# A change to a kernel

A Trainium2 kernel in raw Bass. Each change is traced through the code before it is run; then its result is given, and at the end why.

## The inputs

From the reference program:

~~~python
D_MODEL = 2048
BATCH = 1
SEQ = 256
DEPTH = 1
GRID_W = 64
MIX_WIDTH = D_MODEL
NA_WIDTH = D_MODEL // 4
NA_HEAD_DIM = 64
NA_HEADS = NA_WIDTH // NA_HEAD_DIM
NA_WIN_ROWS = 8
NA_WIN_COLS = 16
RW_WIDTH = 3 * D_MODEL // 8
RW_HEAD_DIM = 64
RW_HEADS = RW_WIDTH // RW_HEAD_DIM
DECAY_LORA = 64
ICLR_LORA = 64
GATE_LORA = 128
RET_WIDTH = MIX_WIDTH - NA_WIDTH - RW_WIDTH
RET_HEAD_DIM = 128
RET_HEADS = RET_WIDTH // RET_HEAD_DIM
RET_CHUNK = 128
NA_IN_COLS = 3 * NA_WIDTH
RW_IN_COLS = 3 * RW_WIDTH + 2 * DECAY_LORA + 2 * ICLR_LORA + GATE_LORA
RET_IN_COLS = 4 * RET_WIDTH
IN_COLS = NA_IN_COLS + RW_IN_COLS + RET_IN_COLS
D_FF = 4 * D_MODEL
NORM_EPS = 1e-6
LNX_EPS = 64e-5
kernel_name = 'hybrid_natten_rwkv7_retention_encoder'
_drawn_inputs = setup_inputs
def setup_inputs(seed: int = 0) -> dict:
    key = jax.random.key(seed)
    ks = jax.random.split(key, 24)
    f32 = jnp.float32
    def nrm(k, shape, scale):
        return jax.random.normal(k, shape, f32) * scale
    def gain(k, shape, base=1.0):
        return base + 0.05 * jax.random.normal(k, shape, f32)
    return {
        'x': nrm(ks[0], (BATCH, SEQ, D_MODEL), 1.0),
        'pre_mix_g': gain(ks[1], (DEPTH, D_MODEL)),
        'w_in': nrm(ks[2], (DEPTH, D_MODEL, IN_COLS), D_MODEL ** -0.5),
        'na_rpb': nrm(ks[3], (DEPTH, NA_HEADS, 2 * NA_WIN_ROWS - 1, 2 * NA_WIN_COLS - 1), 0.5),
        'rw_mu_prev': jax.random.uniform(ks[4], (DEPTH, RW_IN_COLS), f32, 0.0, 0.5),
        'rw_mu_next': jax.random.uniform(ks[5], (DEPTH, RW_IN_COLS), f32, 0.0, 0.5),
        'rw_w0': jax.random.uniform(ks[6], (DEPTH, 2, RW_WIDTH), f32, -4.0, 1.0),
        'rw_w2': nrm(ks[7], (DEPTH, 2, DECAY_LORA, RW_WIDTH), 0.5 * DECAY_LORA ** -0.5),
        'rw_a0': nrm(ks[8], (DEPTH, 2, RW_WIDTH), 0.5),
        'rw_a2': nrm(ks[9], (DEPTH, 2, ICLR_LORA, RW_WIDTH), 0.5 * ICLR_LORA ** -0.5),
        'rw_k_k': gain(ks[10], (DEPTH, RW_WIDTH), 0.85),
        'rw_k_a': gain(ks[11], (DEPTH, RW_WIDTH), 1.0),
        'rw_r_k': nrm(ks[12], (DEPTH, RW_HEADS, RW_HEAD_DIM), 0.1),
        'rw_g2': nrm(ks[13], (DEPTH, GATE_LORA, RW_WIDTH), GATE_LORA ** -0.5),
        'rw_lnx_g': gain(ks[14], (DEPTH, RW_WIDTH)),
        'rw_lnx_b': nrm(ks[15], (DEPTH, RW_WIDTH), 0.02),
        'w_out': nrm(ks[16], (DEPTH, MIX_WIDTH, D_MODEL), MIX_WIDTH ** -0.5),
        'post_mix_g': gain(ks[17], (DEPTH, D_MODEL)),
        'pre_mlp_g': gain(ks[18], (DEPTH, D_MODEL)),
        'w_up': nrm(ks[19], (DEPTH, D_MODEL, D_FF), D_MODEL ** -0.5),
        'w_down': nrm(ks[20], (DEPTH, D_FF, D_MODEL), D_FF ** -0.5),
        'post_mlp_g': gain(ks[21], (DEPTH, D_MODEL)),
    }
def setup_inputs(seed=0):
    import zlib
    import numpy as np
    out = dict(_drawn_inputs(seed))
    spreads = {}
    factors = {'rw_w2': 2.84, 'rw_k_k': 4.04, 'rw_lnx_b': 5.356}
    for name, (base, spread) in spreads.items():
        noise = np.random.default_rng([zlib.crc32(name.encode()), seed]).standard_normal(out[name].shape)
        drawn = base * np.exp(spread * noise) if base else spread * noise
        out[name] = __import__('jax').numpy.asarray(drawn.astype(out[name].dtype))
    for name, factor in factors.items():
        out[name] = (out[name] * factor).astype(out[name].dtype)
    return out
~~~

## The kernel

This version passes the check below. Parts that the changes do not touch are left out, as marked.

~~~python
from contextlib import ExitStack
import math
import numpy as np
import concourse.bass as bass
from concourse import mybir
ALU = mybir.AluOpType
ACT = mybir.ActivationFunctionType
F32 = mybir.dt.float32
F32R = mybir.dt.float32r
AX_X = mybir.AxisListType.X
P = 128
T = 256
TT = T // P
D = 2048
KT = D // P
NA_W, RW_W, RET_W = D // 4, 3 * D // 8, 3 * D // 8
NA_HEADS, NA_HD = NA_W // 64, 64
GRID_W, ROWS, WIN = 64, T // 64, 16
NA_T, RW_CT, RET_CT = 3 * NA_W // P, RW_W // P, RET_W // P
RW_T = 3 * RW_CT + 3
RET_T = 4 * RET_CT
NR_T = NA_T + RET_T
W_IN_T = NR_T + RW_T
FF = 4 * D
FF_T = FF // P
C = 64
# ... lines 27 to 30 left out
HALF = 1024
HALF_KT = KT // 2
RAW = 4
SPLIT = 3
U_RING = 4
OUT_H = 2 * W_IN_T
UP_H = OUT_H + 2 * KT
# ... lines 38 to 43 left out
RW_GROUPS, NR_GROUPS, UP_GROUPS = (RW_T + 1) // 2, NR_T // 2, FF_T // 2
GROUPS = RW_GROUPS + NR_GROUPS
GROUP_OF = {ct: n // 2 for n, ct in enumerate(RW_ORDER)}
def group_tiles(g):
    if g < RW_GROUPS:
        return list(range(2 * g, min(2 * g + 2, RW_T)))
    return [RW_T + 2 * (g - RW_GROUPS), RW_T + 2 * (g - RW_GROUPS) + 1]
def group_of_tile(n):
    return n // 2 if n < RW_T else RW_GROUPS + (n - RW_T) // 2
def column_of_tile(n):
    if n < RW_T:
        return NA_T + RW_ORDER[n]
    return n - RW_T if n - RW_T < NA_T else n
DEPTHS = KT * W_IN_T
# ... lines 58 to 72 stand in the diff
VEC = {}
_at = 0
for _n, _w in (("g1", KT), ("g2", KT), ("mup", RW_T), ("mun", RW_T), ("w0", 2 * RW_CT), ("a0", 2 * RW_CT),
               ("kk", RW_CT), ("ka", RW_CT), ("rk", RW_CT), ("lg", RW_CT), ("lb", RW_CT)):
# ... lines 77 to 80 left out
    table, at = {}, 0
# ... lines 82 to 87 left out
def constants():
# ... lines 89 to 91 left out
        dst, (lo, hi) = (c, CST[name]) if name in CST else (late, LATE[name])
# ... lines 93 to 96 left out
    turn = np.zeros((P, P), np.float32)
# ... lines 98 to 133 left out
def layer(nc, x, pre_mix_g, w_in, na_rpb, rw_mu_prev, rw_mu_next, rw_w0, rw_w2, rw_a0, rw_a2, rw_k_k, rw_k_a,
          rw_r_k, rw_g2, rw_lnx_g, rw_lnx_b, w_out, post_mix_g, pre_mlp_g, w_up, w_down, post_mlp_g,
          cst_d, late_d, decay_d, out):
    with ExitStack() as ctx:
# ... lines 138 to 144 left out
        act_hi = sb("act_hi", [P, KT, T], F32R)
        act_lo = sb("act_lo", [P, KT, T], F32R)
# ... lines 147 to 149 left out
        small = sb("small", [P, 256])
# ... lines 151 to 153 left out
        bank = [psum[:, b] for b in range(8)]
# ... lines 155 to 161 left out
        ident, ones = const("ident"), const("ones")
# ... lines 163 to 166 left out
        def cut(at, *shape):
            n = int(np.prod(shape))
            assert at + n <= ARENA, (at, n)
            v = arena[:, at:at + n]
            names = "abcd"[:len(shape)]
            if len(shape) == 1:
                return v
            return v.rearrange(f"p ({' '.join(names)}) -> p {' '.join(names)}",
                               **{k: s for k, s in zip(names[1:], shape[1:])})
# ... lines 176 to 179 left out
        NR_MAIN, X1, X2 = 4864, 11008, 14592
# ... lines 181 to 212 left out
        for q, at in enumerate((Q0, Q1)):
# ... lines 214 to 225 left out
        y_rw = cut(Q1, RW_CT, T)
# ... lines 227 to 240 left out
        na_q, na_k, na_v = (lambda i: nr(i)), (lambda i: nr(NA_T // 3 + i)), (lambda i: nr(2 * NA_T // 3 + i))
        ret_q, ret_k, ret_v = (lambda i: nr(NA_T + i)), (lambda i: nr(NA_T + RET_CT + i)), (lambda i: nr(NA_T + 2 * RET_CT + i))
        ret_g = cut(nr_at(NA_T + 3 * RET_CT), RET_CT, T)
# ... lines 244 to 246 left out
        W_ = Q1 + 1536
        v_na = cut(W_, TT, NA_W)
        sx = cut(W_ + 1024, 2, TT, T)
        pts = cut(W_ + 2048, 2, TT, TT, P)
        qk = cut(W_ + 3072, 2, T)
        qk_cos = cut(W_ + 3584, 2, T)
        yq = cut(W_ + 4096, TT, P)
        q_s = cut(W_ + 4352, T)
        sts = cut(BK, TT, T)
        junk = cut(BK + 512, TT, P)
        v_tok = cut(BK + 768, TT, P)
# ... lines 258 to 263 stand in the diff
        relu_t = cut(22528, 2, 512)
        o_sb = cut(0, TT, D)
        y_sb = cut(0, TT, D)
        square_out = cut(8192, 2, TT, 2, HALF)
        eps = small[:, 240:241]
        s = {n: sem(n) for n in (
# ... lines 270 to 272 left out
            "hi_half", "lo_half", "gemm_half", "bank_free", "pad_free", "zs_ready",
            "lora_done", "lora_free", "wd_ready", "quarter_done", "kk_sqd", "kk_summed", "kk_root", "kk_ready",
            "cum_ready", "exp_ready", "kb_ready", "bonus_in", "kd_scaled", "kd_ready", "kd_summed", "v_copied", "tilde_ready", "again_ready", "bm_done",
            "bkt_done", "vb_done", "bm_ready", "bkt_ready", "v_taken", "bonus_out", "query_ready", "zd_ready", "zt_ready", "zt_first", "p0_low", "p0_high",
            "p1_done", "v_part", "p1_ready", "q_done", "z_ready", "gy_done", "g_low", "g_high", "u_done", "u_low", "u_high",
# ... lines 278 to 287 stand in the diff
        block = ctx.enter_context(nc.Block())
        def link(eng, counter, name, ins):
            counter[0] += 1
            ins.then_inc(s[name], 1)
            eng.wait_ge(s[name], counter[0])
# ... lines 293 to 297 left out
        def stage_a(gap, feed, tilde, products, level, chunk, starts, closing=(), tail=()):
            def turn(t):
                p = t % 2
                steps = [step for n in range(NC) for step in chunk(t - 1, 1 - p, n)] if t else [nothing] * 3 * NC
                early, between, behind = [()] * 5, [()] * 5, [()] * 5
                if t < RW_CT - 1:
                    square, root, lora_first, lora_second, norm = feed(t + 1)
                    tl = tilde(t + 1, 1 - p)
                    early = [(root,), (), (norm, lora_first), (lora_second,), (tl[0],)]
                    between = [(), (), (), (), (tl[3],)]
                    behind = [(), (), (), tl[1:3], tl[4:6]]
                    square()
                else:
                    behind[4] = closing[0:2]
                products(t, p, steps[:5], early)
                for n in range(len(LEVELS)):
                    level(t, p, n, steps[5 + 2 * n:7 + 2 * n], between[n], behind[n])
# ... lines 315 to 324 left out
            for n in range(NC):
# ... lines 326 to 332 left out
                run(tail[n:n + 1])
                gap()
        PE_STARTS = {15: "root", 19: "lora_first", 22: "lora_second"}
        STARTS = {12: "square", 18: "root", 20: "norm", 21: "lora_first", 24: "lora_second", 26: "sums_0", 29: "keys_0",
# ... lines 337 to 350 stand in the diff
            return view.rearrange("p (c t) -> p c t", t=C)
        @block.sync
        def _(sp):
            for t in range(TT):
                sp.dma_start(x_in[:, t], x[0, t * P:(t + 1) * P]).then_inc(s[("x_in", "x_in_next")[t]], 16)
            sp.dma_start(ident, cst_d[:, 0:P]).then_inc(s["ident_in"], 16)
            w_in_v = w_in[0].rearrange("(k p) c -> p k c", p=P)
            w_up_v = w_up[0].rearrange("(k p) c -> p k c", p=P)
            w_out_v = w_out[0].rearrange("(k p) c -> p k c", p=P)
            w_down_v = w_down[0].rearrange("(k p) c -> p k c", p=P)
# ... lines 361 to 367 stand in the diff
                return view[:, j * HALF_KT:(j + 1) * HALF_KT, col * P:(col + 1) * P]
            def fetch(h):
                if h >= RAW:
                    sp.wait_ge(s["lo_half"], h - RAW + 1)
                src = source(h)
                dst = raw[:, h % RAW, :]
                if len(src.shape) == 3:
                    dst = dst.rearrange("p (k c) -> p k c", k=HALF_KT)
                sp.dma_start(dst, src).then_inc(raw_in[h % RAW], 16)
            fetch(0)
            fetch(1)
            sp.dma_start(cst[:, P:CST_N], cst_d[:, P:CST_N]).then_inc(s["consts_in"], 16)
            for h in range(2, BIAS_H):
                fetch(h)
            sp.wait_ge(s["tilde_ready"], 2 * RW_CT)
            sp.wait_ge(s["query_ready"], 2 * RW_CT)
            sp.wait_ge(s["y_done"], NC * (RW_CT - 1))
            for i in range(ROWS):
                half = GRID_W * (i % 2)
                for r in range(ROWS):
                    src = bass.AP(tensor=na_rpb.tensor, offset=(r - i + 7) * 31 + WIN - 1 - (GRID_W - 1),
                                  ap=[[1, GRID_W], [15 * 31, NA_HEADS], [1, GRID_W]])
                    dst = bias[half:half + GRID_W, :, i // 2, r * GRID_W:(r + 1) * GRID_W]
                    sp.dma_start(dst, src).then_inc(s["bias_in"], 16)
            sp.dma_start(table, late_d).then_inc(s["table_in"], 16)
# ... lines 393 to 400 stand in the diff
                fetch(h)
            sp.wait_ge(s["x1_ready"], 2 * TT)
            sp.dma_start(gains, post_mlp_g.broadcast_to([P, D])).then_inc(s["gain_in"], 16)
            for h in range(UP_H + KT, END_H):
                fetch(h)
            for t in range(TT):
                for j in range(2):
                    cols = slice(j * HALF, (j + 1) * HALF)
                    sp.wait_ge(s["o_ready"], 2 * t + j + 1)
                    sp.dma_start(out[0, t * P:(t + 1) * P, cols], o_sb[:, t, cols]).then_inc(s["out_written"], 16)
            sp.wait_ge(s["out_written"], 16 * 2 * TT)
        @block.gpsimd
        def _(pool):
            for _ in range(2):
                pool.sem_inc(s["relu_free"], 1)
            pool.wait_ge(s["h_lo"], KT)
# ... lines 417 to 420 left out
            def tilde(t, p):
# ... lines 422 to 425 left out
                def first():
# ... lines 427 to 490 left out
            pool.wait_ge(s["table_in"], 16)
            win = late_const("win").unsqueeze(1).broadcast_to([P, TT * ROWS, GRID_W])
# ... lines 493 to 501 stand in the diff
            for q in range(UP_GROUPS):
                pool.wait_ge(s["bank_free"], GROUPS + q + 1)
# ... lines 504 to 506 left out
        def _(dve):
# ... lines 508 to 513 left out
            for t in range(TT):
                dve.wait_ge(s["sq_done"], t + 1)
                dve.reciprocal(small[:, 6 + t:7 + t], small[:, 4 + t:5 + t]).then_inc(s["rs_done"], 1)
                dve.wait_ge(s["rs_done"], t + 1)
                for j in range(2):
                    cols = slice(j * HALF, (j + 1) * HALF)
                    dve.tensor_scalar(x_n[:, t, cols], x_in[:, t, cols], small[:, 6 + t:7 + t], None, ALU.mult).then_inc(
# ... lines 521 to 534 left out
            def lo(h):
                dve.wait_ge(s["hi_half"], h + 1)
                if h >= SPLIT:
                    dve.wait_ge(s["gemm_half"], h - SPLIT + 1)
                dve.tensor_tensor(w_lo[:, h % SPLIT], raw[:, h % RAW], w_hi[:, h % SPLIT].bitcast(F32),
                                  ALU.subtract).then_inc(s["lo_half"], 1)
# ... lines 541 to 543 left out
            def shift(g):
                tiles = group_tiles(g)
                dve.wait_ge(s["bank_free"], g + 1)
# ... lines 547 to 557 left out
            at = {"gap": 0, "lo": 1, "shift": 0}
            def gap():
                done = DONE[at["gap"]]
                while at["shift"] < RW_GROUPS and KT * (group_tiles(at["shift"])[-1] + 1) + SHIFT_LAG <= done:
                    shift(at["shift"])
                    at["shift"] += 1
                while at["lo"] < OUT_H and (at["gap"] == LAST_GAP or HALF_KT * (at["lo"] - SPLIT + 1) + LO_LAG <= done):
                    lo(at["lo"])
                    at["lo"] += 1
                at["gap"] += 1
            def crossed(dst, src, name):
                half = slice(NC, 2 * NC)
                for e in range(2):
                    h, o = slice(e * C, e * C + C), slice((1 - e) * C, (2 - e) * C)
                    last = dve.transpose(dst[o, half].rearrange("p n t -> p (n t)"),
                                         src[h, half].rearrange("p n t -> p (n t)"))
                last.then_inc(s[name], 1)
            def transposed(dst, src, d, name):
                half = slice(d * NC, (d + 1) * NC)
                dve.transpose(dst[:, half].rearrange("p n t -> p (n t)"), src[:, half].rearrange("p n t -> p (n t)")).then_inc(
# ... lines 578 to 670 left out
            def level(t, p, n, steps, between, behind):
                def take_p(d):
                    half = slice(d * NC, (d + 1) * NC)
                    dve.wait_ge(s["p1_done"], 10 * t + (2 * n + d + 1))
                    dve.tensor_tensor(p1s[:, half], bank[4 + d][:, 0:T].rearrange("p (n t) -> p n t", t=C),
                                      off[:, n + 1].unsqueeze(1).broadcast_to([P, NC, C]),
                                      ALU.mult).then_inc(s["p1_ready"], 1)
# ... lines 678 to 733 left out
                    dve.tensor_tensor(y_i[C:P, order], gy[0][C:P], y_i[C:P, order], ALU.add).then_inc(s["y_added"], 1)
# ... lines 735 to 745 left out
                    dve.wait_ge(s["y_added"], 2 * tiles.stop)
# ... lines 747 to 766 left out
            for t in range(RW_CT):
                dve.wait_ge(s["yt_done"], t // 2 + 1)
                nxt(dve.tensor_scalar(y_rw[:, t], yt_bank[t // 2][:, (t % 2) * T:(t % 2 + 1) * T],
                                      vect("lg")[:, t:t + 1], vect("lb")[:, t:t + 1], ALU.mult, ALU.add))
            nxt(dve.tensor_tensor(y_rw, y_rw, zr, ALU.add))
            dve.wait_ge(s["gate_ready"], 3)
            dve.tensor_tensor(y_rw, y_rw, gate, ALU.mult).then_inc(s["y_rw_ready"], 1)
# ... lines 774 to 787 stand in the diff
                top = small[:, 160:164]
                dve.tensor_reduce(top.rearrange("p (e t) -> p e t", e=2), scores, AX_X, ALU.max).then_inc(
# ... lines 790 to 799 stand in the diff
                sin2 = late_const("sin").unsqueeze(1).broadcast_to([P, 2, T])
                dve.tensor_tensor(qk, bank[0].rearrange("p (a t) -> p a t", a=2), sin2, ALU.mult).then_inc(
# ... lines 802 to 852 stand in the diff
                return psum[:, 4 * t + 2 * j:4 * t + 2 * j + 2].rearrange("p b n -> p (b n)")
            def gained(stage, t):
                rs = small[:, 200 + 16 * stage + t:201 + 16 * stage + t]
                count = TT * stage + t + 1
                dve.wait_ge(s["yss_done"], 2 * count - 1)
                dve.tensor_tensor(y_sb[:, t, 0:HALF], out_half(t, 0), gains[:, 0:HALF], ALU.mult)
                dve.wait_ge(s["yss_done"], 2 * count)
                nxt(dve.tensor_tensor(y_sb[:, t, HALF:D], out_half(t, 1), gains[:, HALF:D], ALU.mult))
                dve.wait_ge(s["yroot_done"], count)
                dve.reciprocal(rs, rs).then_inc(s["yrs_done"], 1)
                dve.wait_ge(s["yrs_done"], count)
# ... lines 864 to 868 left out
            def scale_h(t):
                rs = small[:, 232 + t:233 + t]
                dve.wait_ge(s["hroot_done"], t + 1)
                dve.reciprocal(rs, rs).then_inc(s["hrs_done"], 1)
                dve.wait_ge(s["hrs_done"], t + 1)
# ... lines 874 to 907 left out
        def _(act):
# ... lines 909 to 928 left out
            def hi(h):
                raw_landed(act, h)
                if h >= SPLIT:
                    act.wait_ge(s["gemm_half"], h - SPLIT + 1)
                act.activation(w_hi[:, h % SPLIT], raw[:, h % RAW], ACT.Copy).then_inc(s["hi_half"], 1)
# ... lines 934 to 939 left out
                act.wait_ge(s["gemm_half"], 2 * (tiles[-1] + 1))
# ... lines 941 to 947 left out
            def to_nr(g):
                tiles = group_tiles(g)
                j = tiles[0] - RW_T
                act.wait_ge(s["gemm_half"], 2 * (tiles[-1] + 1))
                if j + 1 >= ZPAD_TILE:
                    act.wait_ge(s["pad_free"], 2 + RW_GROUPS)
# ... lines 954 to 962 left out
                act.activation(cut(nr_at(j), 2 * T), bank[6 + g % 2], ACT.Copy).then_inc(s["bank_free"], 1)
            at = {"gap": 0, "hi": 1, "drain": 0}
            def drain_until(depth):
                while at["drain"] < GROUPS and KT * (group_tiles(at["drain"])[-1] + 1) <= depth:
                    if at["drain"] < RW_GROUPS:
                        to_zs(at["drain"])
                    else:
                        to_nr(at["drain"])
                    at["drain"] += 1
            def drain_rest():
                drain_until(DEPTHS)
            def gap():
                done = DONE[at["gap"]]
                drain_until(done - DRAIN_LAG)
                while at["hi"] < OUT_H and (at["gap"] == LAST_GAP or HALF_KT * (at["hi"] - SPLIT + 1) + HI_LAG <= done):
                    hi(at["hi"])
                    at["hi"] += 1
                at["gap"] += 1
            def feed(t):
                def square():
                    act.wait_ge(s["pad_free"], 3 + GROUP_OF[K_(t)])
                    act.wait_ge(s["kk_summed"], t)
                    act.activation(kk_sq, zk[:, t], ACT.Square, scale=vect("kk")[:, t:t + 1]).then_inc(s["kk_sqd"], 1)
# ... lines 986 to 1065 left out
            def chunk(b, q, n):
# ... lines 1067 to 1071 left out
                def u():
                    act.wait_ge(s["u_done"], 4 * b + (n + 1))
                    act.activation(uv[q][0:C, both, 0], bank[3][0:C, 0:2 * C].rearrange("p (d v) -> p d v", d=2),
                                   ACT.Copy).then_inc(s["u_low"], 1)
                def y():
# ... lines 1077 to 1082 left out
                    act.activation(y_i[C:P, order], gy[0][C:P], ACT.Copy).then_inc(s["y_copied"], 1)
                return g, u, y
            rstd = small[:, 128:128 + RW_CT * NC]
            def root(tiles, count):
                act.wait_ge(s["ln_ms"], count)
                part = rstd[:, tiles.start * NC:tiles.stop * NC]
                act.activation(part, part, ACT.Sqrt).then_inc(s["ln_root"], 1)
            def take_gate(n):
                act.wait_ge(s["gate_done"], n + 1)
                act.activation(gate[:, 2 * n:2 * n + 2].rearrange("p a t -> p (a t)"), gate_bank[n], ACT.Copy).then_inc(
                    s["gate_ready"], 1)
            stage_a(gap, feed, tilde, products, level, chunk, STARTS,
                    closing=[nothing] * 5 + [lambda: root(slice(0, RW_CT - 1), 1)],
# ... lines 1096 to 1112 stand in the diff
                    act.wait_ge(s["mx_ready"], i + 1)
                    for e in range(2):
                        for t in range(TT):
                            n = 2 * e + t
                            act.activation(sx[:, e, t], scores[:, e, t], ACT.Exp, bias=small[:, 160 + n:161 + n],
# ... lines 1118 to 1154 stand in the diff
                total = small[:, base + j:base + j + 1]
                act.activation(out, src, ACT.Square, accum_out=total).then_inc(s[sums_done], 1)
# ... lines 1157 to 1162 left out
            def out_sums(stage, end):
                base = 192 + 16 * stage
                for t in range(TT):
                    for j in range(2):
                        if t == TT - 1 and j == 1:
                            act.wait_ge(s["gemm_half"], end)
# ... lines 1169 to 1174 left out
            for t in range(TT):
                for j in range(2):
                    act.wait_ge(s["x1_ready"], 2 * t + j + 1)
# ... lines 1178 to 1205 left out
        def _(pe):
# ... lines 1207 to 1235 left out
            def gap():
                g = at_gap[0]
                for x in range(DONE[g], DONE[g + 1]):
                    n, kt = x // KT, x % KT
                    q = group_of_tile(n)
                    first = group_tiles(q)[0] == n
                    if n == 0:
                        pe.wait_ge(s["h_lo"], max(kt + 1, 11))
                    if kt == 0 and first and q >= 2:
                        pe.wait_ge(s["bank_free"], q - 1)
                    depth(bank[6 + q % 2][:, 0:T] if first else bank[6 + q % 2][:, T:2 * T], x // HALF_KT, kt)
                at_gap[0] += 1
# ... lines 1248 to 1448 left out
            stage_a(gap, feed, tilde, products, level, chunk, PE_STARTS,
                    tail=[lambda n=n: gate_products(n) for n in range(3)] + [turn_first])
            gap()
# ... lines 1452 to 1464 stand in the diff
                    h = slice(e * C, e * C + C)
                    pe.matmul(bank[2 + e], flip, bias[:, i * 2 + e].rearrange("p t k -> p (t k)"),
                              start=True, stop=False)
                    for t in range(TT):
# ... lines 1469 to 1509 stand in the diff
                pe.wait_ge(s["st_ready"], i + 1)
# ... lines 1511 to 1533 stand in the diff
                    tokens = slice(t * P, (t + 1) * P)
                    for lhs, w, start, stop in ((lhs_hi, w_hi, first, False), (lhs_hi, w_lo, False, False),
                                                (lhs_lo, w_hi, False, final)):
                        for b in range(2):
                            last = pe.matmul(bank[4 * t + 2 * j + b], lhs[:, tokens],
                                             w[:, h % SPLIT, b * 512:(b + 1) * 512], start=start, stop=stop)
                    return last
                pe.wait_ge(s["lo_half"], 2 * n + 1)
                if final:
                    pe.wait_ge(s["lo_half"], 2 * n + 2)
                    part(0, 0).then_inc(s["quarter_done"], 1)
                    part(0, 1).then_inc(s["quarter_done"], 1)
# ... lines 1546 to 1562 stand in the diff
                if n % 2 == 0 and q >= 2:
                    pe.wait_ge(s["bank_free"], GROUPS + q - 1)
                for kt in range(KT):
                    if n == 0:
                        pe.wait_ge(s["h_lo"], KT + kt + 1)
                    depth(bank[q % 2][:, (n % 2) * T:(n % 2 + 1) * T], UP_H + 2 * n + kt // HALF_KT, kt)
# ... lines 1569 to 1586 left out
~~~

## The check

Each version is built for the chip and then run in the instruction-level simulator with its race detector on. The run must end, and the outputs must be finite and agree with the reference within bounds. A version can fail by a data race, a semaphore race, a deadlock, NaN or inf, wrong values, a read of memory that it has not written, or a refusal by the build. The simulator fills memory that was never written with NaN and refuses most reads of bytes that still belong to an earlier tile.

## Change 1, to the kernel above

~~~diff
--- before.py
+++ after.py
@@ -58,15 +58,20 @@
 DENSE_STEP, DENSE_GAPS = 8, 2 * RW_T
 TURN_GAPS, TAIL_GAPS = 5 + 2 * len(LEVELS), 3 * NC
 TAIL_DEPTHS, LAST_DEPTHS = 4 * TAIL_GAPS, 24
+ATTEND_GAPS, RETAIN_GAPS = 6, 3
+MIX_GAPS = 1 + NA_T // 3 * ATTEND_GAPS + (RET_CT - NA_T // 3) * RETAIN_GAPS
+MIX_DEPTHS = 19 * KT // 2
 def depths_before():
-    done = [DENSE_STEP * n for n in range(DENSE_GAPS)]
-    turns = DEPTHS - DENSE_STEP * DENSE_GAPS - TAIL_DEPTHS - LAST_DEPTHS
-    gaps = RW_CT * TURN_GAPS
-    done += [DENSE_STEP * DENSE_GAPS + turns * n // gaps for n in range(gaps)]
-    done += [done_at_tail(n) for n in range(TAIL_GAPS + 1)]
-    return done + [DEPTHS]
-def done_at_tail(n):
-    return DEPTHS - LAST_DEPTHS - TAIL_DEPTHS + TAIL_DEPTHS * n // TAIL_GAPS
+    def spread(first, depths, gaps):
+        return [first + depths * n // gaps for n in range(gaps)]
+    tail = DEPTHS - MIX_DEPTHS - LAST_DEPTHS - TAIL_DEPTHS
+    dense = DENSE_STEP * DENSE_GAPS
+    done = spread(0, dense, DENSE_GAPS)
+    done += spread(dense, tail - dense, RW_CT * TURN_GAPS)
+    done += spread(tail, TAIL_DEPTHS, TAIL_GAPS)
+    done += spread(tail + TAIL_DEPTHS, LAST_DEPTHS, 1)
+    done += spread(DEPTHS - MIX_DEPTHS, MIX_DEPTHS, MIX_GAPS - 1)
+    return done + [DEPTHS, DEPTHS]
 DONE = depths_before()
 LAST_GAP = len(DONE) - 2
 HI_LAG, LO_LAG, DRAIN_LAG, SHIFT_LAG = 2, 5, 2, 6
@@ -258,6 +263,7 @@
         y_f = cut(1536, RET_CT, T)
         silu_s = cut(0, RET_CT, T)
         o_all = cut(LATE_W, RET_CT, TT, P)
+        y_na = cut(X2 + 1536, NA_T // 3, T)
         u = cut(0, FF_T, T)
         x1 = cut(16384, TT, D)
         gains = cut(20480, D)
@@ -278,10 +284,9 @@
             "s_done", "s_ready", "dec_ready", "y_done", "y_copied", "y_added",
             "ln_ms", "ln_root", "ln_ready", "gate_done", "gate_ready", "yt_done", "y_rw_ready",
             "bias_ready", "vna_done", "vna_ready", "q_ready", "sc_done", "mx_ready", "p_ready", "rinv_ready",
-            "pt_done", "pt_ready", "o_done", "yq_ready", "yqt_done", "y_na_hi", "y_na_lo",
+            "pt_done", "pt_ready", "o_done", "yq_ready", "yqt_done", "y_na_ready",
             "silu_sig", "silu_ready", "rot_in", "rot_done", "qk_ready", "vt_done", "v_tok_ready", "st_done", "st_ready",
-            "ro_done", "ro_ready", "ret_ms", "ret_root", "ret_rs", "on_ready", "ont_done", "yf_ready", "y_ret_hi",
-            "y_rw_hi", "y_lo", "yss_done", "ypart_done", "yroot_done", "yrs_done", "x1_ready", "hss_done", "hpart_done", "hroot_done", "hrs_done",
+            "ro_done", "ro_ready", "ret_ms", "ret_root", "ret_rs", "on_ready", "ont_done", "yf_ready", "y_hi", "y_lo", "yss_done", "ypart_done", "yroot_done", "yrs_done", "x1_ready", "hss_done", "hpart_done", "hroot_done", "hrs_done",
             "relu_free", "uhi_done", "ulo_done", "o_ready",
             "dve_step")}
         raw_in = [sem(f"raw_in{r}") for r in range(RAW)]
@@ -337,14 +342,22 @@
                   31: "sums_1", 33: "keys_1"}
         def gap_of_turn(t, n):
             return DENSE_GAPS + t * TURN_GAPS + 5 + 2 * n
+        def gap_of_mix(i):
+            return DENSE_GAPS + RW_CT * TURN_GAPS + TAIL_GAPS + 2 + min(i, NA_T // 3) * ATTEND_GAPS + \
+                max(i - NA_T // 3, 0) * RETAIN_GAPS
+        def drained(eng, j):
+            eng.wait_ge(s["bank_free"], RW_GROUPS + j // 2 + 1)
         def due(depth):
             return next(g for g in range(len(DONE)) if DONE[g] >= min(depth, DEPTHS))
         assert due(16 * (RW_T + 32) + DRAIN_LAG) > gap_of_turn(RW_CT - 1, -2)
         assert due(16 * (RW_T + 30) + DRAIN_LAG) > gap_of_turn(RW_CT - 2, 2)
         assert due(16 * (RW_T + 28) + DRAIN_LAG) > gap_of_turn(RW_CT - 3, 0)
+        for i in range(RET_CT):
+            assert due(KT * (RW_T + (NA_T + 2 * RET_CT + i) // 2 * 2 + 2) + DRAIN_LAG) < gap_of_mix(i), i
         bias_from = DONE[gap_of_turn(RW_CT - 1, 4)]
         BIAS_H = next(h for h in range(OUT_H) if HALF_KT * (h - SPLIT + 1) + LO_LAG >= bias_from) + RAW
-        OUT_BEGUN = [(OUT_H, OUT_H + 1), (OUT_H + 2,)]
+        OUT_ORDER = list(range(NA_T // 3, NA_T // 3 + RW_CT)) + list(range(NA_T // 3)) + \
+            list(range(NA_T // 3 + RW_CT, KT))
         def raw_landed(eng, h):
             eng.wait_ge(raw_in[h % RAW], 16 * (h // RAW + 1))
         def chunks(view):
@@ -361,7 +374,7 @@
             def source(h):
                 n, j = h // 2, h % 2
                 if OUT_H <= h < UP_H:
-                    return w_out_v[:, n - OUT_H // 2, j * HALF:(j + 1) * HALF]
+                    return w_out_v[:, OUT_ORDER[n - OUT_H // 2], j * HALF:(j + 1) * HALF]
                 if h >= DOWN_H:
                     return w_down_v[:, n - DOWN_H // 2, j * HALF:(j + 1) * HALF]
                 view, col = (w_in_v, column_of_tile(n)) if h < OUT_H else (w_up_v, n - UP_H // 2)
@@ -393,8 +406,7 @@
             sp.dma_start(decay.rearrange("p h x -> p (h x)"), decay_d).then_inc(s["decay_in"], 16)
             for h in range(BIAS_H, OUT_H + KT):
                 fetch(h)
-            sp.wait_ge(s["y_na_lo"], NA_T // 3)
-            sp.wait_ge(s["y_lo"], RW_CT + RET_CT)
+            sp.wait_ge(s["y_lo"], KT)
             sp.dma_start(x1, x[0].rearrange("(t p) d -> p t d", p=P)).then_inc(s["x_again"], 16)
             sp.dma_start(gains, post_mix_g.broadcast_to([P, D])).then_inc(s["gain_in"], 16)
             for h in range(OUT_H + KT, UP_H + KT):
@@ -493,9 +505,9 @@
             for h in range(NA_HEADS):
                 b_h = bias[:, h].rearrange("p t (r c) -> p (t r) c", c=GRID_W)
                 pool.tensor_tensor(b_h, b_h, win, ALU.add).then_inc(s["bias_ready"], 1)
-            pool.wait_ge(s["bank_free"], GROUPS)
-            pool.wait_ge(s["y_lo"], RW_CT)
+            pool.wait_ge(s["y_added"], 2 * RW_CT)
             for i in range(RET_CT):
+                drained(pool, NA_T + RET_CT + i)
                 pool.wait_ge(s["qk_ready"], 2 * i)
                 for n, src in enumerate((ret_q(i), ret_k(i))):
                     pool.tensor_tensor(qk_cos[:, n], src, late_const("cos"), ALU.mult).then_inc(s["rot_in"], 1)
@@ -774,14 +786,9 @@
             def scale_q(i):
                 dve.wait_ge(s["sc_done"], i)
                 dve.tensor_scalar(q_s, na_q(i), NA_HD ** -0.5, None, ALU.mult).then_inc(s["q_ready"], 1)
-            dve.wait_ge(s["bank_free"], GROUPS)
+            drained(dve, NA_T)
             scale_q(0)
-            for k in range(RW_CT):
-                dve.wait_ge(s["y_rw_hi"], k + 1)
-                dve.tensor_tensor(act_lo[:, NA_T // 3 + k], y_rw[:, k], act_hi[:, NA_T // 3 + k].bitcast(F32),
-                                  ALU.subtract).then_inc(s["y_lo"], 1)
-            dve.wait_ge(s["silu_sig"], 1)
-            dve.tensor_tensor(ret_g, ret_g, silu_s, ALU.mult).then_inc(s["silu_ready"], 1)
+            gap()
             base = step[0]
             def maxima(i):
                 dve.wait_ge(s["sc_done"], i + 1)
@@ -790,10 +797,7 @@
                     s["dve_step"], 1)
                 dve.wait_ge(s["dve_step"], i + (base + 1))
                 dve.tensor_scalar(top, top, -1.0, None, ALU.mult).then_inc(s["mx_ready"], 1)
-            def turn(i):
-                attend, more = i < NA_T // 3, i < NA_T // 3 - 1
-                if more:
-                    scale_q(i + 1)
+            def rotate(i):
                 dve.wait_ge(s["rot_done"], i + 1)
                 dve.wait_ge(s["rot_in"], 2 * i + 2)
                 dve.wait_ge(s["st_done"], i)
@@ -802,51 +806,71 @@
                     s["qk_ready"], 1)
                 dve.wait_ge(s["qk_ready"], 2 * i + 1)
                 dve.tensor_tensor(qk, qk, qk_cos, ALU.add).then_inc(s["qk_ready"], 1)
-                if not attend:
-                    for h in OUT_BEGUN[i - NA_T // 3]:
-                        lo(h)
-                if attend:
-                    dve.wait_ge(s["p_ready"], 4 * i + 4)
-                    dve.reciprocal(small[:, 168:172], small[:, 164:168]).then_inc(s["rinv_ready"], 1)
-                    for e in range(2):
-                        dve.wait_ge(s["pt_done"], 2 * i + (e + 1))
-                        dve.tensor_copy(pts[:, e], bank[4 + e].rearrange("p (a b q) -> p a b q", a=2, b=2)).then_inc(
-                            s["pt_ready"], 1)
+            def take_p(i, e):
+                dve.wait_ge(s["pt_done"], 2 * i + (e + 1))
+                dve.tensor_copy(pts[:, e], bank[4].rearrange("p (a b q) -> p a b q", a=2, b=2)).then_inc(
+                    s["pt_ready"], 1)
+            def decayed(i):
                 dve.wait_ge(s["decay_in"], 16)
                 dve.wait_ge(s["st_done"], i + 1)
                 dve.wait_ge(s["ro_done"], i)
                 for m in range(TT):
-                    last = dve.tensor_tensor(sts[:, m], bank[1][:, m * T:(m + 1) * T],
+                    last = dve.tensor_tensor(sts[:, m], bank[0][:, m * T:(m + 1) * T],
                                              decay[:, i, P - m * P:P - m * P + T], ALU.mult)
                 last.then_inc(s["st_ready"], 1)
+            def turn(i):
+                attend, more = i < NA_T // 3, i < NA_T // 3 - 1
                 if more:
-                    maxima(i + 1)
+                    scale_q(i + 1)
+                rotate(i)
+                gap()
                 if attend:
-                    dve.wait_ge(s["y_na_hi"], i + 1)
-                    dve.tensor_tensor(act_lo[:, i], bank[6][:, T:2 * T], act_hi[:, i].bitcast(F32),
-                                      ALU.subtract).then_inc(s["y_na_lo"], 1)
+                    dve.wait_ge(s["p_ready"], 4 * i + 4)
+                    dve.reciprocal(small[:, 168:172], small[:, 164:168]).then_inc(s["rinv_ready"], 1)
+                    take_p(i, 0)
+                    gap()
+                    take_p(i, 1)
+                    if more:
+                        maxima(i + 1)
+                    gap()
+                decayed(i)
+                gap()
+                gap()
+                if attend:
+                    gap()
             maxima(0)
             for i in range(RET_CT):
                 turn(i)
+            assert at["lo"] == OUT_H and at["gap"] == len(DONE) - 1
             step[0] = base + NA_T // 3
+            def rest_of(n):
+                k = OUT_ORDER[n]
+                src = y_rw[:, n] if n < RW_CT else y_na[:, k] if k < NA_T // 3 else y_f[:, n - RW_CT - NA_T // 3]
+                dve.wait_ge(s["y_hi"], n + 1)
+                dve.tensor_tensor(act_lo[:, k], src, act_hi[:, k].bitcast(F32), ALU.subtract).then_inc(s["y_lo"], 1)
+            for h in range(OUT_H, OUT_H + 2):
+                lo(h)
+            rest_of(0)
             ss = small[:, 176:176 + RET_CT * TT]
             dve.wait_ge(s["ro_ready"], 3 * RET_CT)
             dve.tensor_scalar(ss, ss, 1.0 / P, EPS, ALU.mult, ALU.add).then_inc(s["ret_ms"], 1)
+            dve.wait_ge(s["silu_sig"], 1)
+            dve.tensor_tensor(ret_g, ret_g, silu_s, ALU.mult).then_inc(s["silu_ready"], 1)
             dve.wait_ge(s["ret_root"], 1)
             dve.reciprocal(ss, ss).then_inc(s["ret_rs"], 1)
             dve.wait_ge(s["ret_rs"], 1)
             o_flat = o_all.rearrange("p h t v -> p (h t) v")
             dve.tensor_tensor(o_flat, o_flat, ss.unsqueeze(2).broadcast_to([P, RET_CT * TT, P]), ALU.mult).then_inc(
                 s["on_ready"], 1)
+            rest_of(1)
             dve.wait_ge(s["silu_ready"], 1)
-            for h in range(RET_CT):
-                dve.wait_ge(s["ont_done"], h + 1)
-                dve.tensor_tensor(y_f[:, h], bank[2 + h][:, 0:T], ret_g[:, h], ALU.mult).then_inc(s["yf_ready"], 1)
-            for h in range(RET_CT):
-                k = (NA_W + RW_W) // P + h
-                dve.wait_ge(s["y_ret_hi"], h + 1)
-                dve.tensor_tensor(act_lo[:, k], y_f[:, h], act_hi[:, k].bitcast(F32),
-                                  ALU.subtract).then_inc(s["y_lo"], 1)
+            for n in range(RET_CT // 2):
+                dve.wait_ge(s["ont_done"], n + 1)
+                dve.tensor_tensor(y_f[:, 2 * n:2 * n + 2], bank[5 + n].rearrange("p (a t) -> p a t", a=2),
+                                  ret_g[:, 2 * n:2 * n + 2], ALU.mult).then_inc(s["yf_ready"], 1)
+            lo(OUT_H + 2)
+            for n in range(2, KT):
+                rest_of(n)
             for h in range(OUT_H + SPLIT, UP_H + 1):
                 lo(h)
             def out_half(t, j):
@@ -1096,17 +1120,11 @@
                     tail=[lambda n=n: take_gate(n) for n in range(3)])
             gap()
             root(slice(RW_CT - 1, RW_CT), 2)
-            drain_rest()
-            assert at["hi"] == OUT_H and at["drain"] == GROUPS and at["gap"] == len(DONE) - 1
             for t in range(TT):
                 act.wait_ge(s["vna_done"], t + 1)
                 act.wait_ge(s["y_added"], 2 * RW_CT)
-                act.activation(v_na[:, t], bank[6 + t], ACT.Copy).then_inc(s["vna_ready"], 1)
-            act.wait_ge(s["y_rw_ready"], 1)
-            act.activation(silu_s, ret_g, ACT.Sigmoid).then_inc(s["silu_sig"], 1)
-            for t in range(RW_CT):
-                act.activation(act_hi[:, NA_T // 3 + t], y_rw[:, t], ACT.Copy).then_inc(s["y_rw_hi"], 1)
-            act.wait_ge(s["silu_ready"], 1)
+                act.activation(v_na[:, t], bank[2 + t], ACT.Copy).then_inc(s["vna_ready"], 1)
+            gap()
             def turn(i):
                 attend = i < NA_T // 3
                 if attend:
@@ -1118,37 +1136,63 @@
                                            accum_out=small[:, 164 + n:165 + n]).then_inc(s["p_ready"], 1)
                 act.wait_ge(s["vt_done"], i + 1)
                 act.wait_ge(s["ro_done"], i)
-                act.activation(v_tok, bank[7][:, 0:T].rearrange("p (t v) -> p t v", t=TT), ACT.Copy).then_inc(
+                act.activation(v_tok, bank[5][:, 0:T].rearrange("p (t v) -> p t v", t=TT), ACT.Copy).then_inc(
                     s["v_tok_ready"], 1)
-                if not attend:
-                    for h in OUT_BEGUN[i - NA_T // 3]:
-                        hi(h)
+                gap()
+                if attend:
+                    gap()
+                    gap()
+                gap()
                 if attend:
                     act.wait_ge(s["rinv_ready"], i + 1)
                     act.wait_ge(s["o_done"], i + 1)
                     for e in range(2):
                         for t in range(TT):
                             n = 2 * e + t
-                            act.activation(yq[:, t, e * C:(e + 1) * C], bank[6][:, (2 * t + e) * C:(2 * t + e + 1) * C],
+                            act.activation(yq[:, t, e * C:(e + 1) * C], bank[1][:, (2 * t + e) * C:(2 * t + e + 1) * C],
                                            ACT.Copy, scale=small[:, 168 + n:169 + n]).then_inc(s["yq_ready"], 1)
                 act.wait_ge(s["ro_done"], i + 1)
                 act.wait_ge(s["ro_ready"], 3 * i)
-                act.activation(o_all[:, i].rearrange("p t v -> p (t v)"), bank[7][:, T:2 * T],
+                act.activation(o_all[:, i].rearrange("p t v -> p (t v)"), bank[5][:, T:2 * T],
                                ACT.Copy).then_inc(s["ro_ready"], 1)
                 for t in range(TT):
-                    act.activation(junk[:, t], bank[7][:, T + t * P:T + (t + 1) * P], ACT.Square,
+                    act.activation(junk[:, t], bank[5][:, T + t * P:T + (t + 1) * P], ACT.Square,
                                    accum_out=small[:, 2 * i + 176 + t:2 * i + 177 + t]).then_inc(s["ro_ready"], 1)
+                gap()
                 if attend:
                     act.wait_ge(s["yqt_done"], i + 1)
-                    act.activation(act_hi[:, i], bank[6][:, T:2 * T], ACT.Copy).then_inc(s["y_na_hi"], 1)
+                    act.activation(y_na[:, i], bank[1][:, T:2 * T], ACT.Copy).then_inc(s["y_na_ready"], 1)
+                    gap()
             for i in range(RET_CT):
                 turn(i)
+            drain_rest()
+            assert at["hi"] == OUT_H and at["drain"] == GROUPS and at["gap"] == len(DONE) - 1
+            def head_of(n):
+                k = OUT_ORDER[n]
+                if n < RW_CT:
+                    act.wait_ge(s["y_rw_ready"], 1)
+                    src = y_rw[:, n]
+                elif k < NA_T // 3:
+                    act.wait_ge(s["y_na_ready"], k + 1)
+                    src = y_na[:, k]
+                else:
+                    h = n - RW_CT - NA_T // 3
+                    act.wait_ge(s["yf_ready"], h // 2 + 1)
+                    src = y_f[:, h]
+                act.wait_ge(s["gemm_half"], OUT_H)
+                act.activation(act_hi[:, k], src, ACT.Copy).then_inc(s["y_hi"], 1)
+            for h in range(OUT_H, OUT_H + 2):
+                hi(h)
+            head_of(0)
+            act.wait_ge(s["bank_free"], GROUPS)
+            act.activation(silu_s, ret_g, ACT.Sigmoid).then_inc(s["silu_sig"], 1)
             ss = small[:, 176:176 + RET_CT * TT]
             act.wait_ge(s["ret_ms"], 1)
             act.activation(ss, ss, ACT.Sqrt).then_inc(s["ret_root"], 1)
-            for h in range(RET_CT):
-                act.wait_ge(s["yf_ready"], h + 1)
-                act.activation(act_hi[:, (NA_W + RW_W) // P + h], y_f[:, h], ACT.Copy).then_inc(s["y_ret_hi"], 1)
+            head_of(1)
+            hi(OUT_H + 2)
+            for n in range(2, KT):
+                head_of(n)
             for h in range(OUT_H + SPLIT, UP_H + 1):
                 hi(h)
             def half_squares(j, src, out, base, rs, count, sums_done, part_done, root_done):
@@ -1452,13 +1496,14 @@
             pe.wait_ge(s["gate_ready"], 3)
             pe.wait_ge(s["ln_ready"], 2)
             turn_y(range(RW_CT - 2, RW_CT))
-            pe.wait_ge(s["bank_free"], GROUPS)
+            drained(pe, NA_T)
+            pe.wait_ge(s["y_rw_ready"], 1)
             for t in range(TT):
                 for n in range(NA_W // P):
-                    last = pe.transpose(bank[6 + t][:, n * P:(n + 1) * P], na_v(n)[:, t * P:(t + 1) * P], ident)
+                    last = pe.transpose(bank[2 + t][:, n * P:(n + 1) * P], na_v(n)[:, t * P:(t + 1) * P], ident)
                 last.then_inc(s["vna_done"], 1)
+            gap()
             pe.wait_ge(s["bias_ready"], NA_HEADS)
-            pe.wait_ge(s["y_rw_ready"], 1)
             def attention_scores(i):
                 pe.wait_ge(s["q_ready"], i + 1)
                 for e in range(2):
@@ -1469,41 +1514,50 @@
                         last = pe.matmul(bank[2 + e][:, t * T:(t + 1) * T], q_s[h, t * P:(t + 1) * P], na_k(i)[h, :],
                                          start=False, stop=t == TT - 1)
                 last.then_inc(s["sc_done"], 1)
+            def turn_p(i, e):
+                pe.wait_ge(s["pt_ready"], 2 * i + e)
+                pe.wait_ge(s["p_ready"], 4 * i + (2 * e + 2))
+                for kt in range(TT):
+                    for t in range(TT):
+                        last = pe.transpose(bank[4][:, (2 * kt + t) * P:(2 * kt + t + 1) * P],
+                                            sx[:, e, t, kt * P:(kt + 1) * P], ident)
+                last.then_inc(s["pt_done"], 1)
             def turn(i):
                 attend, more = i < NA_T // 3, i < NA_T // 3 - 1
                 pe.wait_ge(s["qk_ready"], 2 * i)
+                pe.wait_ge(s["st_ready"], i)
+                drained(pe, NA_T + RET_CT + i)
                 for n, src in enumerate((ret_q(i), ret_k(i))):
                     last = pe.matmul(bank[0][:, n * T:(n + 1) * T], turn_pairs, src, start=True, stop=True)
                 last.then_inc(s["rot_done"], 1)
                 pe.wait_ge(s["v_tok_ready"], i)
                 pe.wait_ge(s["ro_ready"], 3 * i)
+                drained(pe, NA_T + 2 * RET_CT + i)
                 for t in range(TT):
-                    last = pe.transpose(bank[7][:, t * P:(t + 1) * P], ret_v(i)[:, t * P:(t + 1) * P], ident)
+                    last = pe.transpose(bank[5][:, t * P:(t + 1) * P], ret_v(i)[:, t * P:(t + 1) * P], ident)
                 last.then_inc(s["vt_done"], 1)
+                gap()
                 if attend:
-                    pe.wait_ge(s["pt_ready"], 2 * i)
-                    for e in range(2):
-                        pe.wait_ge(s["p_ready"], 4 * i + (2 * e + 2))
-                        for kt in range(TT):
-                            for t in range(TT):
-                                last = pe.transpose(bank[4 + e][:, (2 * kt + t) * P:(2 * kt + t + 1) * P],
-                                                    sx[:, e, t, kt * P:(kt + 1) * P], ident)
-                        last.then_inc(s["pt_done"], 1)
+                    turn_p(i, 0)
+                    gap()
+                    turn_p(i, 1)
                     if more:
+                        pe.wait_ge(s["p_ready"], 4 * i + 4)
                         attention_scores(i + 1)
+                    gap()
                 pe.wait_ge(s["qk_ready"], 2 * i + 2)
-                pe.wait_ge(s["st_ready"], i)
                 for m in range(TT):
-                    last = pe.matmul(bank[1][:, m * T:(m + 1) * T], qk[:, 1, m * P:(m + 1) * P], qk[:, 0], start=True,
+                    last = pe.matmul(bank[0][:, m * T:(m + 1) * T], qk[:, 1, m * P:(m + 1) * P], qk[:, 0], start=True,
                                      stop=True)
                 last.then_inc(s["st_done"], 1)
+                gap()
                 if attend:
                     pe.wait_ge(s["pt_ready"], 2 * i + 2)
-                    pe.wait_ge(s["y_na_lo"], i)
+                    pe.wait_ge(s["y_na_ready"], i)
                     for t in range(TT):
                         for e in range(2):
                             for kt in range(TT):
-                                last = pe.matmul(bank[6][:, (2 * t + e) * C:(2 * t + e + 1) * C], pts[:, e, kt, t],
+                                last = pe.matmul(bank[1][:, (2 * t + e) * C:(2 * t + e + 1) * C], pts[:, e, kt, t],
                                                  v_na[:, kt, i * P + e * C:i * P + (e + 1) * C], start=kt == 0,
                                                  stop=kt == TT - 1)
                     last.then_inc(s["o_done"], 1)
@@ -1511,23 +1565,29 @@
                 pe.wait_ge(s["v_tok_ready"], i + 1)
                 for t in range(TT):
                     for m in range(TT):
-                        last = pe.matmul(bank[7][:, T + t * P:T + (t + 1) * P], sts[:, m, t * P:(t + 1) * P], v_tok[:, m],
+                        last = pe.matmul(bank[5][:, T + t * P:T + (t + 1) * P], sts[:, m, t * P:(t + 1) * P], v_tok[:, m],
                                          start=m == 0, stop=m == TT - 1)
                 last.then_inc(s["ro_done"], 1)
+                gap()
                 if attend:
                     pe.wait_ge(s["yq_ready"], 4 * i + 4)
                     for t in range(TT):
-                        last = pe.transpose(bank[6][:, T + t * P:T + (t + 1) * P], yq[:, t], ident)
+                        last = pe.transpose(bank[1][:, T + t * P:T + (t + 1) * P], yq[:, t], ident)
                     last.then_inc(s["yqt_done"], 1)
+                    gap()
             pe.wait_ge(s["vna_ready"], TT)
             attention_scores(0)
             for i in range(RET_CT):
                 turn(i)
-            pe.wait_ge(s["on_ready"], 1)
-            for h in range(RET_CT):
-                for t in range(TT):
-                    last = pe.transpose(bank[2 + h][:, t * P:(t + 1) * P], o_all[:, h, t], ident)
-                last.then_inc(s["ont_done"], 1)
+            def turn_o():
+                pe.wait_ge(s["on_ready"], 1)
+                pe.wait_ge(s["bank_free"], GROUPS)
+                for n in range(RET_CT // 2):
+                    for h in range(2):
+                        for t in range(TT):
+                            last = pe.transpose(bank[5 + n][:, h * T + t * P:h * T + (t + 1) * P], o_all[:, 2 * n + h, t],
+                                                ident)
+                    last.then_inc(s["ont_done"], 1)
             def rows(n, lhs_hi, lhs_lo, first=False, final=False):
                 def part(t, j):
                     h = 2 * n + j
@@ -1546,17 +1606,25 @@
                     part(1, 0).then_inc(s["quarter_done"], 1)
                     part(1, 1).then_inc(s["gemm_half"], 2)
                     return
+                if first and n == OUT_H // 2:
+                    part(0, 0)
+                    pe.wait_ge(s["lo_half"], 2 * n + 2)
+                    part(0, 1)
+                    turn_o()
+                    pe.wait_ge(s["yf_ready"], RET_CT // 2)
+                    part(1, 0).then_inc(s["gemm_half"], 1)
+                    part(1, 1).then_inc(s["gemm_half"], 1)
+                    return
                 for j in range(2):
                     if j:
                         pe.wait_ge(s["lo_half"], 2 * n + 2)
                     part(1, j)
-                    if first and j == 0 and n > UP_H // 2:
+                    if first and j == 0:
                         pe.wait_ge(s["bank_free"], GROUPS + UP_GROUPS)
                     part(0, j).then_inc(s["gemm_half"], 1)
-            pe.wait_ge(s["y_na_lo"], NA_T // 3)
-            pe.wait_ge(s["y_lo"], RW_CT + RET_CT)
             for n in range(KT):
-                rows(OUT_H // 2 + n, act_hi[:, n], act_lo[:, n], n == 0, n == KT - 1)
+                pe.wait_ge(s["y_lo"], n + 1)
+                rows(OUT_H // 2 + n, act_hi[:, OUT_ORDER[n]], act_lo[:, OUT_ORDER[n]], n == 0, n == KT - 1)
             turned(y_sb, KT)
             for n in range(FF_T):
                 q = n // 2
~~~

### Trace

1. The diff, in order.
- Schedule: `MIX_DEPTHS`, `MIX_GAPS` and a new `DONE`; the last 152 projection depths move into the attention/retention turns.
- `y_na = cut(X2 + 1536, ...)`, 1024 words. Semaphores become `y_na_ready`, `y_hi`, `y_lo`.
- `gap_of_mix`, `drained` and `OUT_ORDER`; `w_out` rows are fetched in that order.
- SP waits `y_lo` 16. Pool waits `y_added` 12 and `drained`.
- VectorE: turns split by `gap()`, `rest_of`, banks 0, 4 and 5 to 7.
- ScalarE: `drain_rest` moves behind the turns, `gap()` inside them, `head_of`, banks 1, 2, 3 and 5.
- TensorE: same gaps, banks 0 to 5 in the turns, `turn_o` on 5 to 7 inside the first output row.

2. Constants. NA_T = 12, RW_CT = RET_CT = 6, RW_T = 21, W_IN_T = 57, KT = 16, so DEPTHS = 912 and OUT_H = 114. GROUPS = 11 + 18 = 29. MIX_DEPTHS = 19·16//2 = 152. MIX_GAPS = 1 + 4·6 + 2·3 = 31.

3. Do the gap counts agree? Call the index of the `LAST_DEPTHS` entry L. After it `DONE` holds 30 mix entries and two of 912, so gaps L to L+31 exist. TensorE makes one after `stage_a`, one after the `na_v` transposes, then 6 in each of 4 turns and 3 in each of 2: 32. ScalarE prints the same. VectorE prints 31 from its mix onward, with its gap L in a left-out line. Counts match.

4. Are the `drained` waits met? `drained(pe, NA_T + 2 * RET_CT)` needs `bank_free` 24, tiles through 48, whose last depth is 784. The assertion computes (24+i)//2·2+2 = 26 for i = 0, giving 16·47+2 = 754 ≤ DONE[L+1] = 760. These disagree by a tile pair. `group_tiles` settles it: group 11+12 = 23 holds tiles 21+24 = 45 and 46, so `bank_free` 24 means depth 16·47 = 752. The assertion is right, and the 48/784 figure was a miscount. For i = 2 the need is 786, first reached six mix gaps on, before gap_of_mix(2) at twelve. Closed.

5. Banks in the turns. Bank 4 is reused by `turn_p(i, 1)` behind `pt_ready` 2i+1. Bank 0 goes from rotation to state after `qk_ready` 2i+2 and back after `st_ready` i. Bank 1 waits `y_na_ready` i, then `yq_ready` 4i+4. Bank 5 waits `v_tok_ready` and `ro_ready` 3i. Scores in banks 2 and 3 are rewritten after `p_ready` 4i+4. Banks 6 and 7 stay with the projection until `turn_o`, which waits `bank_free` 29. Each reuse has its wait.

6. Can the weight halves feed each TensorE gap? TensorE runs `for x in range(DONE[g], DONE[g + 1])` with half `x // HALF_KT`. ScalarE issues `hi(h)` in gap g only if 8(h−2)+2 ≤ DONE[g] or g is LAST_GAP. VectorE issues `lo(h)` only if 8(h−2)+5 ≤ DONE[g] or g is LAST_GAP.
- First dense gap: DONE 0 to 8, half 0 only, made ahead (`"hi": 1`, `"lo": 1`).
- Dense gap n: half n; `lo` allows 8(n−1)+5 ≤ 8n, thus n+1 is present.
- A mix gap, for example 760 to 765: half 95; 8·94+5 = 757 ≤ 760 allows `lo` 96.
- Gap L: DONE[L] = 912−152−24 = 736 and DONE[L+1] = 760. The depths 736 to 759 use halves 92, 93 and 94.

7. Is half 94 issued by gap L? For ScalarE, 8·92+2 = 738 > 736, so `hi` stops at 93. For VectorE, 8·92+5 = 741 > 736, so `lo` stops at 93 as well. LAST_GAP is now `len(DONE) - 2` = L+31, so its escape no longer applies here. Before the change this gap was LAST_GAP itself (the old ScalarE assertion on `at["gap"]` right after it fixes that), and every remaining half was issued in it.

8. Can ScalarE reach its next gap? Its printed order after gap L is `root(slice(RW_CT - 1, RW_CT), 2)`, `act.wait_ge(s["vna_done"], t + 1)`, two copies, then `gap()`. The first `hi(94)` is in that later gap, since DONE[L+1] = 760 ≥ 738. The removed `drain_rest()` would not have issued it either, as it only empties banks.

9. Can `vna_done` rise first? TensorE's order is `stage_a(...)`, `gap()` (gap L), `turn_y`, `drained`, `y_rw_ready`, then the transposes with `last.then_inc(s["vna_done"], 1)`. They stand behind the depths 752 to 759, which use half 94. The body of `depth` is left out, but those matmuls read the split weight slot 94 % 3, and the printed `rows` shows the guard used for such reads, `lo_half` ≥ h+1, here 95. `lo(94)` itself waits `hi_half` 95. The Trainium skill's TensorE page says matmuls start and complete in program order, so the transposes do not overtake the blocked ones.

10. The cycle: TensorE in gap L waits for `lo_half` 95; that needs `hi_half` 95; ScalarE issues `hi(94)` only past `vna_done` 1; TensorE signals that only past gap L. VectorE's printed next gap also sits behind `y_rw_ready`, which needs `yt_done` from `turn_y` after gap L. Wherever VectorE's own gap L is placed, the ScalarE half of the cycle is in printed lines. Could the slot or bank waits hide another issuer? Slot 94 % 3 is free at `gemm_half` 92 and `bank_free` 23 is met at depth 734 ≥ 720, so only the issue condition stops it; no other caller of `hi` stands between.

11. Remaining places. `head_of` waits `gemm_half` 114 before overwriting `act_hi`. `x1` at 16384 overlaps `y_na` (if X2 = 14592, words 16128 to 17152), and SP's `y_lo` 16 covers all its reads. `OUT_ORDER` is used alike for fetch and lhs. `qk_cos` is now written after `y_added` 12 without `y_rw_ready`; the neighbours of that region are left out, so nothing is decided there.

12. Weighing: the possible overlap in step 11 rests on unseen lines. The cycle in step 10 follows from fixed numbers and queue order on every schedule, before any mix turn starts. The forecast is that the run stops with TensorE waiting for weight half 94 and ScalarE waiting for `vna_done`.

Verdict before the run: it deadlocks (chance of passing: 5 in 100).

### Result

The version deadlocked.

~~~text
DeadlockException: Deadlock detected!
simulate(): machine quiescent with 43 timeline(s) still parked — deadlock:
  core 0 I-10796: parked on SemWait { wait: SyncWait { sync_type: semaphore, id: 125, ant_name: Some("lo_half"), wait_mode: sem_ge_imm, wait_value: Some(95), wait_reg: None }, receive_overhead_ns: 29 }
  core 0 I-10813
~~~

## Trying a fix

Steps 6 to 10 found it: I-10796, parked on `lo_half` 95, wants half 94, while `LAST_GAP` has moved. I-10813's wait is cut off. With `LAST_DEPTHS` 16 that gap begins at 744, past the 738 and 741 that half 94 needs; the mix gaps already fit.

~~~diff
--- before.py
+++ after.py
@@ -58,5 +58,5 @@
 DENSE_STEP, DENSE_GAPS = 8, 2 * RW_T
 TURN_GAPS, TAIL_GAPS = 5 + 2 * len(LEVELS), 3 * NC
-TAIL_DEPTHS, LAST_DEPTHS = 4 * TAIL_GAPS, 24
+TAIL_DEPTHS, LAST_DEPTHS = 4 * TAIL_GAPS, 16
 ATTEND_GAPS, RETAIN_GAPS = 6, 3
 MIX_GAPS = 1 + NA_T // 3 * ATTEND_GAPS + (RET_CT - NA_T // 3) * RETAIN_GAPS
~~~

The gap now runs from 744 to 759 and both engines issue half 94 in it, before ScalarE waits for `vna_done`. The eight depths move into the turns, likely four per gap, which the lags allow; the mix entries and gap counts stay. Main risk: the mix phase has never run, and left-out placements could hide a race around `qk_cos`, `y_na` or the `y_rw` that is now read late. The printed waits there look complete. Chance of passing: 72 in 100.

The patched version passed the check.

The pass confirms that the schedule now feeds the gap and that the mix phase runs clean; the patched version was not run on a chip. It cures the fault, giving up only the placement of eight depths. "both engines issue half 94 in it" is false for ScalarE: 738 ≤ 740 puts that one gap earlier. I-10796 may be SP's `fetch(98)`, which also waits for 95.

## Why change 1 failed

The rule comes from the code: each engine runs its queue in order, so whatever a gap of TensorE reads must be issued by both producers before they wait for a count that TensorE raises only after that gap. In the passing kernel `at["gap"] == LAST_GAP` ensured that, since it issued all remaining halves in this gap. A chip would hang too: the Trainium skill's page on debugging hangs lists unsatisfiable semaphore waits as a cause. Not run.

The trace in hindsight. Right, by the real cause. Steps 6 to 10 decided it. Recounting finds one slip, harmless. Step 4 says "first reached six mix gaps on, before gap_of_mix(2) at twelve", mixing two bases: depth 786 is due at L+7, six past L+1, while gap_of_mix(2) is L+14, thirteen past it. Step 4's 784 was corrected within the step.

Step 9 rested on the left-out body of `depth`. The message fits that guard but does not settle it, since SP can wait for the same value. The patched version, which changes only the spread of the depths over the gaps and `BIAS_H`, which is computed from `DONE`, supports it. VectorE's own gap L stays unprinted and is not needed for the cycle. Step 11's doubt over `qk_cos` was left open; the patch does not touch it, and the passing run reports no race there.

To carry over. When a change alters a schedule, check for each slot that every producer issues what the consumer needs in that slot before the producer waits for a count that the consumer raises only after it. Where entries are appended and the last slot had an escape such as `at["gap"] == LAST_GAP`, recompute the old last slot by hand first.
